# A change to a kernel

A Trainium2 kernel in Tile for eight cores. Each change is traced through the code before it is run; then its result is given, and at the end why.

## The inputs

From the reference program:

~~~python
D_MODEL = 2048
BATCH = 1
SEQ = 256
DEPTH = 1
N_MIXERS = 4
GROUP_WIDTH = D_MODEL // N_MIXERS
N_HEADS_GLA = 4
N_HEADS_GDN = 4
N_POOL_GROUPS = 4
N_HEADS_FOX = 4
HEAD_DIM = GROUP_WIDTH // 4
GLA_KEY_DIM = HEAD_DIM // 2
GLA_GATE_RANK = 16
GLA_GATE_TAU = 16.0
GDN_CONV = 4
POOL_WINDOWS = (2, 4, 8, 16)
POOL_GROUP_DIM = GROUP_WIDTH // N_POOL_GROUPS
CHUNK = 64
FOX_BLOCK = 128
D_FF = 256 * int(math.ceil(8 * D_MODEL / 3 / 256))
FFN_CONV = 3
EPS = 1e-6
IN_SPLITS = (
    N_HEADS_GLA * GLA_KEY_DIM,
    N_HEADS_GLA * GLA_KEY_DIM,
    GROUP_WIDTH,
    GROUP_WIDTH,
    GLA_GATE_RANK,
    3 * GROUP_WIDTH,
    GROUP_WIDTH,
    N_HEADS_GDN,
    N_HEADS_GDN,
    GROUP_WIDTH,
    GROUP_WIDTH,
    GROUP_WIDTH,
    GROUP_WIDTH,
    N_HEADS_FOX,
)
IN_WIDTH = sum(IN_SPLITS)
SPLIT_IDX = tuple(sum(IN_SPLITS[:i + 1]) for i in range(len(IN_SPLITS) - 1))
kernel_name = "hybrid_parallel_heads_block"
~~~

## The kernel

This version passes the check below. Parts that the changes do not touch are left out, as marked.

~~~python
from concourse import mybir
import concourse.bass as bass
import numpy as np
import ml_dtypes
F32 = mybir.dt.float32
BF = mybir.dt.bfloat16
ACT = mybir.ActivationFunctionType
ALU = mybir.AluOpType
AX = mybir.AxisListType
EPS = 1e-6
G8 = [list(range(8))]
def input_shard_spec():
    A = ("core_a", "core_b", "hbm")
    return {
        "w_out": (None, None, A),
        "ffn_w_gate": (None, None, A),
        "ffn_w_up": (None, None, A),
        "ffn_w_down": (None, A, None),
        "ffn_conv_w": (None, None, A),
        "ffn_conv_b": (None, A),
    }
def _consts():
# ... lines 23 to 35 left out
    sel = (j[None, :] - 112) == (i[:, None] % 16)
    late = [sel]
    R, p = i // 16, i % 16
    for tt in range(2):
        for half in range(2):
            m = tt * 64 + (R // 2) * 16 + p
            late.append(((R % 2) == half)[:, None] & (m[:, None] == i[None, :]))
    same = ((i[:, None] // 64) == (i[None, :] // 64)) & ((i[:, None] % 16) == (i[None, :] % 16))
    late.append(same)
    late = np.concatenate([m.astype(np.float32) for m in late], 1)
    pool = np.zeros((4, 128, 384), np.float32)
    t = np.arange(256)
    for gi, win in enumerate((2, 4, 8, 16)):
        M = np.zeros((256, 256), np.float32)
        for tt in range(256):
            lo = max(0, tt - win + 1)
            M[tt, lo:tt + 1] = 1.0 / min(tt + 1, win)
            M[tt, tt] -= 1.0
        MT = M.T
        pool[gi, :, 0:256] = MT[0:128, :]
        pool[gi, :, 256:384] = MT[128:256, 128:256]
    b = ml_dtypes.bfloat16
    return early.astype(b), late.astype(b), pool.astype(b)
def kernel(tc, ins, outs):
    nc = tc.nc
    from contextlib import ExitStack
    with ExitStack() as ctx:
        sb = ctx.enter_context(tc.sbuf_pool(name="sb", bufs=1))
        wk = ctx.enter_context(tc.sbuf_pool(name="wk", bufs=2))
        pp = ctx.enter_context(tc.psum_pool(name="pp", bufs=8))
        ctx.enter_context(tc.manual_schedule(engines={mybir.EngineType.SP}))
        _body(tc, nc, ins, outs, sb, wk, pp)
def _body(tc, nc, ins, outs, sb, wk, pp):
    V, S, GP, PE, SY = nc.vector, nc.scalar, nc.gpsimd, nc.tensor, nc.sync
    pid = nc.partition_id()
    cur_pool = [sb]
    def T(shape, dt=BF, name=None, pool=None, tag=None):
        p = pool if pool is not None else cur_pool[0]
        if tag is not None:
            return p.tile(shape, dt, name=name, tag=tag)
        return p.tile(shape, dt, name=name)
    from contextlib import contextmanager
    @contextmanager
    def scope(name):
        with tc.sbuf_pool(name=name, bufs=1) as p:
            old = cur_pool[0]
            cur_pool[0] = p
            try:
                yield p
            finally:
                cur_pool[0] = old
    early_scope = scope("early")
    ep = early_scope.__enter__()
    cur_pool[0] = sb
    def P(shape, dt=F32, name="ps"):
        return pp.tile(shape, dt, tag="ps", name=name)
    def mm(out, l, r, start=True, stop=True):
        return PE.matmul(out, l, r, start=start, stop=stop)
    early, late, poolc = _consts()
    d_early = nc.inline_tensor(early, name="c_early")
    d_late = nc.inline_tensor(late, name="c_late")
    d_pool = nc.inline_tensor(poolc, name="c_pool")
    crow = T([16, 128], name="crow")
    SY.dma_start(out=crow[:], in_=ins["c"][0].rearrange("(k p) -> k p", p=128))
    cst = T([128, 13 * 128], name="cst")
    SY.dma_start(out=cst[:], in_=d_early[:, :])
    (ident, uinc, ustr, lstr, negu, b16u, b16l, c16u, c16l, c32u, c32l, c64u, c64l) = [cst[:, i * 128:(i + 1) * 128] for i in range(13)]
    wmod = ins["w_mod"][0].rearrange("(k p) n -> p k n", p=128)
    wms = {}
    def load_wm(i):
        wms[i] = T([128, 16, 256], name="wm%d" % i, tag="wm%d" % {1: 0, 0: 1, 2: 0, 4: 1, 3: 2, 5: 3}[i])
        return SY.dma_start(out=wms[i][:], in_=wmod[:, :, bass.ds(pid * 256 + i * 2048, 256)])
    vrow = T([30, 128], name="vrow")
    GP.dma_start(out=vrow[0:16, :], in_=ins["norm_mix"][0].rearrange("(k p) -> k p", p=128))
    for i in range(6):
        GP.dma_start(out=vrow[16 + 2 * i:18 + 2 * i, :], in_=ins["b_mod"][0].rearrange("(k p) -> k p", p=128)[bass.ds(pid * 2 + 16 * i, 2), :])
    GP.dma_start(out=vrow[28:30, :], in_=ins["norm_ffn"][0].rearrange("(k p) -> k p", p=128)[bass.ds(pid * 2, 2), :])
    load_wm(1)
    xt = T([128, 2, 2048], name="xt", pool=ep)
    for tt in range(2):
        SY.dma_start(out=xt[:, tt, :], in_=ins["x"][0, tt * 128:(tt + 1) * 128, :])
    load_wm(0)
    identf = T([128, 128], F32, name="identf")
    V.tensor_copy(identf[:], ident)
    uincf = T([128, 128], F32, name="uincf")
    V.tensor_copy(uincf[:], uinc)
    onesb = T([128, 128], name="onesb")
    GP.memset(onesb[:], 1.0)
    onesf = T([128, 128], F32, name="onesf")
    GP.memset(onesf[:], 1.0)
    mhalf = T([128, 8], F32, name="mhalf")
    GP.memset(mhalf[:], -0.5)
    epsT = T([128, 1], F32, name="epsT")
    GP.memset(epsT[:], EPS)
    cth = T([16, 128], F32, name="cth")
    S.activation(cth[:], crow[:], ACT.Tanh, scale=0.5)
    csr = T([16, 128], F32, name="csr")
    V.scalar_tensor_tensor(out=csr[:], in0=cth[:], scalar=1.0, in1=crow[:], op0=ALU.add, op1=ALU.mult)
    csb = T([16, 128], name="csb")
    V.tensor_scalar(out=csb[:], in0=csr[:], scalar1=0.5, scalar2=None, op0=ALU.mult)
    pc = P([128, 16], BF)
    PE.transpose(pc[:], csb[:], ident[0:16, 0:16])
    cs = T([128, 16], name="cs")
    V.tensor_copy(cs[:], pc[:])
    pv = P([128, 30], BF)
    PE.transpose(pv[:], vrow[:], ident[0:30, 0:30])
    vc = T([128, 30], F32, name="vc")
    V.tensor_copy(vc[:], pv[:])
    def gemv_cols(i):
        pm = P([128, 2])
        for dt in range(2):
            for k in range(16):
                mm(pm[:, dt:dt + 1], wms[i][:, k, dt * 128:(dt + 1) * 128], cs[:, k:k + 1], start=(k == 0), stop=(k == 15))
        o = T([128, 2], F32, name="mod%d" % i)
        V.tensor_tensor(out=o[:], in0=pm[:], in1=vc[:, 16 + 2 * i:18 + 2 * i], op=ALU.add)
        return o
    ssx = T([128, 2], F32, name="ssx")
    junk = T([128, 2048], name="junk", pool=ep)
    xn = T([128, 2, 2048], name="xn", pool=ep)
    rx = T([128, 2], F32, name="rx")
    for tt in range(2):
        S.activation(junk[:], xt[:, tt, :], ACT.Square, accum_out=ssx[:, tt:tt + 1])
    V.tensor_scalar(out=rx[:], in0=ssx[:], scalar1=1.0 / 2048, scalar2=EPS, op0=ALU.mult, op1=ALU.add)
    GP.tensor_tensor(out=rx[:], in0=rx[:], in1=mhalf[:, 0:2], op=ALU.pow)
    for tt in range(2):
        V.tensor_scalar(out=xn[:, tt, :], in0=xt[:, tt, :], scalar1=rx[:, tt:tt + 1], scalar2=None, op0=ALU.mult)
    xT = T([128, 16, 256], name="xT", pool=ep)
    for g in range(4):
        px = P([128, 4, 256], BF)
        for kk in range(4):
            for tt in range(2):
                k = g * 4 + kk
                PE.transpose(px[:, kk, tt * 128:(tt + 1) * 128], xn[:, tt, k * 128:(k + 1) * 128], ident)
        if g % 2 == 0:
            V.tensor_copy(xT[:, g * 4:g * 4 + 4, :], px[:])
        else:
            S.copy(xT[:, g * 4:g * 4 + 4, :], px[:])
    m1 = gemv_cols(1)
    m0 = gemv_cols(0)
    msend = T([128, 4], F32, name="msend")
    V.tensor_copy(msend[:, 0:2], m0[:])
    V.tensor_scalar(out=msend[:, 2:4], in0=m1[:], scalar1=1.0, scalar2=None, op0=ALU.add)
    mall = T([128, 8, 4], F32, name="mall")
    def bcast(dst, src, pat, **kw):
        with tc.collective(replica_groups=G8, shared_outs=[dst], sems=1) as cc:
            (sem,) = cc.sems
            inc = cc.remote_dma_broadcast_einops(dst, src, remote_sem=sem, **pat)
            cc.wait_inc(sem, inc, acquire=[dst])
    bcast(mall[:], msend[:], dict(repeat="R p f -> S p R f"))
    A1 = T([128, 8, 2], F32, name="A1")
    V.tensor_tensor(out=A1[:], in0=mall[:, :, 2:4], in1=vc[:, 0:16].rearrange("p (r d) -> p r d", d=2), op=ALU.mult)
    hT = T([128, 16, 256], name="hT", tag="hT")
    for k in range(16):
        V.tensor_scalar(out=hT[:, k, :], in0=xT[:, k, :], scalar1=A1[:, k // 2, k % 2:k % 2 + 1],
                        scalar2=mall[:, k // 2, k % 2:k % 2 + 1], op0=ALU.mult, op1=ALU.add)
    early_scope.__exit__(None, None, None)
    cur_pool[0] = sb
    wi = T([128, 16, 768], name="wi", tag="wi")
    wsm = T([128, 16, 16], name="wsm")
    win = ins["w_in"][0].rearrange("(k p) n -> p k n", p=128)
    ybuf = T([128, 2, 256], name="ybuf")
    def ldw(c0, n, off):
        SY.dma_start(out=wi[:, :, c0:c0 + n], in_=win[:, :, bass.ds(off, n)])
    def projT(c0, n=128):
        p = P([128, 256])
        for k in range(16):
            mm(p[0:n, :], wi[:, k, c0:c0 + n], hT[:, k, :], start=(k == 0), stop=(k == 15))
        return p
    def projN(c0, n, w=None):
        w = wi if w is None else w
        p = P([128, 2, n])
        for tt in range(2):
            for k in range(16):
                mm(p[:, tt, :], hT[:, k, tt * 128:(tt + 1) * 128], w[:, k, c0:c0 + n], start=(k == 0), stop=(k == 15))
        return p
    def rsq(out, in_, n):
        GP.tensor_tensor(out=out, in0=in_, in1=mhalf[:, 0:n], op=ALU.pow)
    def finish(po, gate, n, cols, y0):
        sq = T([128, n, 128], F32, name="fsq%s" % y0)
        S.activation(sq[:], po[:], ACT.Square)
        ss = T([128, n], F32, name="fss%s" % y0)
        V.reduce_sum(out=ss[:], in_=sq[:], axis=AX.X)
        V.tensor_scalar(out=ss[:], in0=ss[:], scalar1=128 * EPS, scalar2=None, op0=ALU.add)
        rr = T([128, n], F32, name="frr%s" % y0)
        rsq(rr[:], ss[:], n)
        yn = T([128, n, 128], name="fyn%s" % y0)
        pt = P([128, n, 128], BF)
        for j in range(n):
            V.scalar_tensor_tensor(out=yn[:, j, :], in0=po[:, j, :], scalar=rr[:, j:j + 1], in1=gate[:, j, :], op0=ALU.mult, op1=ALU.mult)
            PE.transpose(pt[:, j, :], yn[:, j, :], ident)
        return pt
    def gdn_pool(h):
        ldw_small = SY.dma_start(out=wsm[:, :, 0:8], in_=win[:, :, 3600:3608])
        offs = [1552, 2064, 2576, 3088, 3608]
        for j, o in enumerate(offs):
            ldw(j * 128, 128, h * 128 + o)
        cvr = T([13, 128], name="cvr")
        GP.dma_start(out=cvr[0:12, :], in_=ins["gdn_conv"][0].rearrange("j (s c) -> j s c", s=3)[:, :, bass.ds(h * 128, 128)])
        GP.dma_start(out=cvr[12:13, :], in_=ins["pool_scale"][0:1, bass.ds(h * 128, 128)])
        al = T([128, 2], name="al")
        GP.dma_start(out=al[:, 0:1], in_=ins["gdn_a_log"][0:1, bass.ds(h, 1)].broadcast_to([128, 1]))
        GP.dma_start(out=al[:, 1:2], in_=ins["gdn_dt_bias"][0:1, bass.ds(h, 1)].broadcast_to([128, 1]))
        nw = T([128, 128], name="gnw")
        GP.dma_start(out=nw[:], in_=ins["gdn_norm"][0:1, :].broadcast_to([128, 128]))
        wg = T([128, 128], name="pwg")
        GP.dma_start(out=wg[:], in_=ins["pool_w"][0].rearrange("g c d -> (g c) d")[bass.ds(h * 128, 128), :])
        pmt = T([128, 384], name="pmt")
        GP.dma_start(out=pmt[:], in_=d_pool[:, :, :].rearrange("g c d -> (g c) d")[bass.ds(h * 128, 128), :])
        pcv = P([128, 13], BF)
        PE.transpose(pcv[:], cvr[:], ident[0:13, 0:13])
        cv = T([128, 13], F32, name="cv")
        V.tensor_copy(cv[:], pcv[:])
        dg = T([128, 12, 128], name="dg")
        for j in range(12):
            V.tensor_scalar(out=dg[:, j, :], in0=ident, scalar1=cv[:, j:j + 1], scalar2=None, op0=ALU.mult)
        ealog = T([128, 1], F32, name="ealog")
        S.activation(ealog[:], al[:, 0:1], ACT.Exp)
        alf = T([128, 1], F32, name="alf")
        V.tensor_copy(alf[:], al[:, 1:2])
        nw2 = T([128, 128], F32, name="gnw2")
        V.tensor_scalar(out=nw2[:], in0=nw[:], scalar1=0.5 * 128 ** 0.5, scalar2=None, op0=ALU.mult)
        pba = projN(0, 8, wsm)
        ba = T([128, 2, 8], F32, name="ba")
        V.tensor_copy(ba[:], pba[:])
        bs = T([128, 2], F32, name="bs")
        as_ = T([128, 2], F32, name="as_")
        V.tensor_copy(bs[:].unsqueeze(2), ba[:, :, bass.ds(h, 1)])
        V.tensor_copy(as_[:].unsqueeze(2), ba[:, :, bass.ds(h + 4, 1)])
        sp = T([128, 2], F32, name="sp")
        S.activation(sp[:], as_[:], ACT.Softplus, bias=alf[:])
        g = T([128, 2], F32, name="g")
        V.tensor_scalar(out=g[:], in0=sp[:], scalar1=ealog[:, 0:1], scalar2=-1.0, op0=ALU.mult, op1=ALU.mult)
        bt = T([128, 2], F32, name="bt")
        S.activation(bt[:], bs[:], ACT.Tanh, scale=0.5)
        beta = T([128, 2], F32, name="beta")
        V.tensor_scalar(out=beta[:], in0=bt[:], scalar1=0.5, scalar2=0.5, op0=ALU.mult, op1=ALU.add)
        hbeta = T([128, 2], F32, name="hbeta")
        V.tensor_scalar(out=hbeta[:], in0=beta[:], scalar1=0.5, scalar2=None, op0=ALU.mult)
# ... lines 274 to 277 left out
        for tt in range(2):
# ... lines 279 to 282 left out
        GR = T([128, 2, 128], F32, name="GR")
        V.tensor_copy(GR[:], pg[:])
        tmp = T([128, 2, 128], F32, name="gtmp")
        V.tensor_tensor(out=tmp[:], in0=GR[:], in1=identf[:].unsqueeze(1).broadcast_to([128, 2, 128]), op=ALU.mult)
        gc = T([128, 2], F32, name="gc")
        V.reduce_sum(out=gc[:], in_=tmp[:], axis=AX.X)
        D1 = T([128, 2, 128], F32, name="D1")
        D2 = T([128, 2, 128], F32, name="D2")
        for tt in range(2):
# ... lines 292 to 297 left out
        EG = T([128, 128], name="EG")
# ... lines 299 to 304 left out
        V.tensor_tensor(out=bg[:], in0=egc[:], in1=beta[:, 1:2], op=ALU.mult)
        bc2 = lambda m: m.unsqueeze(1).broadcast_to([128, 2, 128])
        G3 = T([128, 2, 128], F32, name="G3")
        GP.tensor_tensor(out=G3[:], in0=E1[:], in1=bc2(uinc), op=ALU.mult)
        G1 = T([128, 2, 128], F32, name="G1")
        V.tensor_tensor(out=G1[:], in0=E1[:], in1=pb[:], op=ALU.mult)
        V.tensor_tensor(out=G1[:], in0=G1[:], in1=bc2(ustr), op=ALU.mult)
        G2 = T([128, 2, 128], F32, name="G2")
        for tt in range(2):
# ... lines 314 to 327 left out
        V.tensor_tensor(out=sq2[:], in0=s2[:, 0:2, :], in1=s2[:, 0:2, :], op=ALU.mult)
# ... lines 329 to 333 left out
        V.tensor_scalar(out=ssb[:], in0=pss[:], scalar1=4 * EPS, scalar2=None, op0=ALU.add)
# ... lines 335 to 342 left out
        V.tensor_tensor(out=qk[:], in0=s2[:, 0:2, :], in1=prow[:].rearrange("p (s a) t -> p s (a t)", s=2), op=ALU.mult)
# ... lines 344 to 347 left out
        V.scalar_tensor_tensor(out=gate[:], in0=gth[:], scalar=1.0, in1=pgt[:], op0=ALU.add, op1=ALU.mult)
        GP.tensor_tensor(out=gate[:], in0=gate[:], in1=bc2(nw2[:]), op=ALU.mult)
# ... lines 350 to 358 left out
        py = P([128, 256])
# ... lines 360 to 362 left out
        for tt in range(2):
# ... lines 364 to 370 left out
        for tt in range(2):
            S.activation(vb[:, tt, :], pn[:, 2 + tt, :], ACT.Copy, scale=hbeta[:, tt:tt + 1])
        qg = T([128, 128], name="qg")
        GP.tensor_tensor(out=qg[:], in0=qk[:, 0, 128:256], in1=EG[:], op=ALU.mult)
        ML = [None, None]
        AT = T([128, 2, 128], name="AT")
        XY = [None, None]
# ... lines 378 to 383 left out
        for tt in range(2):
# ... lines 385 to 418 left out
        for l in range(3):
            nxy = []
            for tt in range(2):
# ... lines 422 to 433 left out
                V.tensor_tensor(out=x2[:, 0:n, :], in0=xy[tt][:, 0:n, :], in1=pr[:, 2:2 + n, :], op=ALU.subtract)
                nxy.append(x2[:])
            xy = nxy
        X = [xy[tt][:, 0, :] for tt in range(2)]
# ... lines 438 to 440 left out
        vn0 = T([128, 128], name="vn0")
        S.copy(vn0[:], pu0[:])
        pw = P([128, 128])
        mm(pw[:], kbg[:], X[1])
        nwT = T([128, 128], name="nwT")
        V.tensor_scalar(out=nwT[:], in0=pw[:], scalar1=-1.0, scalar2=None, op0=ALU.mult)
        pS = P([128, 128])
        mm(pS[:], kS[:], vn0[:])
        S1 = T([128, 128], name="S1")
        S.copy(S1[:], pS[:])
        mm(po[:, 0, :], AT[:, 0, :], vn0[:])
        pu1 = P([128, 128])
        mm(pu1[:], X[1], vb[:, 1, :], stop=False)
        mm(pu1[:], nwT[:], S1[:], start=False)
        vn1 = T([128, 128], name="vn1")
        S.copy(vn1[:], pu1[:])
        mm(po[:, 1, :], qg[:], S1[:], stop=False)
        mm(po[:, 1, :], AT[:, 1, :], vn1[:], start=False)
        pt = finish(po, gate, 2, None, "g")
        S.copy(ybuf[:, 0, :], pt[:].rearrange("p a b -> p (a b)"))
    def gla(i2):
        SY.dma_start(out=wsm[:], in_=win[:, :, 1536:1552])
        ldw(0, 128, i2 * 128)
        ldw(128, 128, i2 * 128 + 256)
        ldw(256, 256, i2 * 256 + 512)
        ldw(512, 256, i2 * 256 + 1024)
        wlr = T([16, 128], name="wlr")
        GP.dma_start(out=wlr[:], in_=ins["gla_w_lr"][0][:, bass.ds(i2 * 128, 128)])
        blr = T([1, 128], name="blr")
        GP.dma_start(out=blr[:], in_=ins["gla_b_lr"][0:1, bass.ds(i2 * 128, 128)])
        nw = T([128, 128], name="lnw")
        GP.dma_start(out=nw[:], in_=ins["gla_norm"][0:1, :].broadcast_to([128, 128]))
        nw2 = T([128, 128], F32, name="lnw2")
        V.tensor_scalar(out=nw2[:], in0=nw[:], scalar1=0.5 * 128 ** 0.5, scalar2=None, op0=ALU.mult)
        pbl = P([128, 1], BF)
        PE.transpose(pbl[:], blr[:], ident[0:1, 0:1])
        nbl = T([128, 1], F32, name="nbl")
        V.tensor_scalar(out=nbl[:], in0=pbl[:], scalar1=-1.0, scalar2=None, op0=ALU.mult)
        plr = P([16, 256])
        for k in range(16):
            mm(plr[:], wsm[:, k, :], hT[:, k, :], start=(k == 0), stop=(k == 15))
        lr = T([16, 256], name="lr")
        S.copy(lr[:], plr[:])
        pz = P([128, 256])
        mm(pz[:], wlr[:], lr[:])
        sp = T([128, 256], F32, name="lsp")
        S.activation(sp[:], pz[:], ACT.Softplus, scale=-1.0, bias=nbl[:])
        ones256 = T([128, 256], F32, name="ones256")
        V.memset(ones256[:], 1.0)
        C = T([128, 256], F32, name="C")
        V.tensor_tensor_scan(out=C[:], data0=ones256[:], data1=sp[:], initial=0.0, op0=ALU.mult, op1=ALU.add)
        Eq = T([128, 384], F32, name="Eq")
        Cb = C[:].rearrange("p (b s) -> p b s", s=32)
        mid = Cb[:, :, 15:16]
        V.tensor_tensor(out=Eq[:, 0:256].rearrange("p (b s) -> p b s", s=32), in0=Cb, in1=mid.broadcast_to([128, 8, 32]), op=ALU.subtract)
        V.tensor_scalar(out=Eq[:, 256:384], in0=C[:, 128:256], scalar1=C[:, 127:128], scalar2=None, op0=ALU.subtract)
        V.tensor_scalar(out=Eq[:, 0:256], in0=Eq[:, 0:256], scalar1=-960.0, scalar2=None, op0=ALU.max)
# ... lines 498 to 501 left out
        V.tensor_scalar(out=Ek[:, 8, :], in0=C[:, 0:128], scalar1=C[:, 127:128], scalar2=None, op0=ALU.subtract)
# ... lines 503 to 513 left out
        V.tensor_tensor(out=qh[:, 0:256], in0=Eqb[:, 0:256], in1=qT[:], op=ALU.mult)
        V.tensor_tensor(out=qh[:, 256:384], in0=Eqb[:, 256:384], in1=qT[:, 128:256], op=ALU.mult)
        kh = T([128, 9, 128], name="kh")
        for tt in range(2):
            V.tensor_tensor(out=kh[:, tt * 4:tt * 4 + 4, :], in0=Ekb[:, tt * 4:tt * 4 + 4, :],
                            in1=kT[:, tt * 128:(tt + 1) * 128].unsqueeze(1).broadcast_to([128, 4, 128]), op=ALU.mult)
        V.tensor_tensor(out=kh[:, 8, :], in0=Ekb[:, 8, :], in1=kT[:, 0:128], op=ALU.mult)
        pvv = projN(256, 256)
        vv = T([128, 2, 256], name="lv")
        S.copy(vv[:], pvv[:])
        pg = projN(512, 256)
        gth = T([128, 2, 256], F32, name="lgth")
        S.activation(gth[:], pg[:], ACT.Tanh, scale=0.5)
        gate = T([128, 4, 128], F32, name="lgate")
        for u in range(2):
            V.scalar_tensor_tensor(out=gate[:, 2 * u:2 * u + 2, :], in0=gth[:, :, u * 128:(u + 1) * 128], scalar=1.0, in1=pg[:, :, u * 128:(u + 1) * 128], op0=ALU.add, op1=ALU.mult)
        GP.tensor_tensor(out=gate[:], in0=gate[:], in1=nw2[:].unsqueeze(1).broadcast_to([128, 4, 128]), op=ALU.mult)
        po = P([128, 4, 128], name="lpo")
        for u in range(2):
# ... lines 533 to 538 left out
            at = T([128, 3, 128], name="lat%d" % u)
            V.tensor_tensor(out=at[:, 0:2, :], in0=pa[:, 0:2, :], in1=uinc.unsqueeze(1).broadcast_to([128, 2, 128]), op=ALU.mult)
            S.copy(at[:, 2, :], pa[:, 2, :])
            vs = slice(u * 128, (u + 1) * 128)
            mm(po[:, 2 * u, :], at[:, 0, :], vv[:, 0, vs])
            mm(po[:, 2 * u + 1, :], at[:, 2, :], vv[:, 0, vs], stop=False)
            mm(po[:, 2 * u + 1, :], at[:, 1, :], vv[:, 1, vs], start=False)
        pt = finish(po, gate, 4, None, "l")
        S.copy(ybuf[:].rearrange("p a b -> p (a b)"), pt[:].rearrange("p a b -> p (a b)"))
    def fox(i2):
        SY.dma_start(out=wsm[:, :, 0:4], in_=win[:, :, 5656:5660])
        ldw(0, 256, i2 * 256 + 4120)
        ldw(256, 256, i2 * 256 + 4632)
        ldw(512, 256, i2 * 256 + 5144)
        fb = T([128, 4], name="fb")
        GP.dma_start(out=fb[:], in_=ins["fox_f_bias"][0:1, :].broadcast_to([128, 4]))
        pf = projN(0, 4, wsm)
        ff = T([128, 2, 4], F32, name="ff")
        V.tensor_tensor(out=ff[:], in0=pf[:], in1=fb[:].unsqueeze(1).broadcast_to([128, 2, 4]), op=ALU.add)
        fs = T([128, 2, 2], F32, name="fs")
        V.tensor_copy(fs[:], ff[:, :, bass.ds(i2 * 2, 2)])
        sp = T([128, 2, 2], F32, name="fsp")
        S.activation(sp[:], fs[:], ACT.Softplus, scale=-1.0)
        spb = T([128, 4, 128], F32, name="spb")
        for u in range(2):
            for tt in range(2):
                V.tensor_scalar(out=spb[:, u * 2 + tt, :], in0=onesf[:], scalar1=sp[:, tt, u:u + 1], scalar2=None, op0=ALU.mult)
        qT, kT = [], []
        for u in range(2):
            p = projT(u * 128)
            q = T([128, 256], name="fq%d" % u)
            S.activation(q[:], p[:], ACT.Copy, scale=128 ** -0.5)
            qT.append(q)
            p = projT(256 + u * 128)
            q = T([128, 256], name="fk%d" % u)
            V.tensor_copy(q[:], p[:])
            kT.append(q)
        pvv = projN(512, 256)
        vv = T([128, 2, 256], name="fv")
        S.copy(vv[:], pvv[:])
        for u in range(2):
            pT = T([128, 3, 128], name="fpT%d" % u)
            ptp = P([128, 3, 128], BF)
            for qt in range(2):
# ... lines 583 to 586 left out
                if qt == 1:
                    mm(pl[:, 128:256], spb[:, u * 2, :], onesf[:], start=False, stop=False)
                    mm(pl[:, 128:256], spb[:, u * 2 + 1, :], uincf[:], start=False, stop=False)
                mm(pl[:, n - 128:n], ident, negu, start=False)
# ... lines 591 to 599 left out
                if qt == 0:
                    PE.transpose(ptp[:, 0, :], pe[:, 0:128], ident)
                else:
                    PE.transpose(ptp[:, 1, :], pe[:, 0:128], ident)
                    PE.transpose(ptp[:, 2, :], pe[:, 128:256], ident)
            V.tensor_copy(pT[:], ptp[:])
            po = P([128, 256])
# ... lines 607 to 609 left out
            mm(po[:, 128:256], vv[:, 1, vs], pT[:, 2, :], start=False)
            S.copy(ybuf[:, u, :], po[:])
    with tc.If(pid < 4) as c1:
        with scope("armG"):
            gdn_pool(pid % 4)
    with c1.Else():
        with tc.If(pid < 6) as c2:
            with scope("armL"):
                gla(pid % 2)
        with c2.Else():
            with scope("armF"):
                fox(pid % 2)
    wo = T([128, 16, 256], name="wo")
    load_wm(2)
    SY.dma_start(out=wo[:], in_=ins["w_out"][0].rearrange("(k p) n -> p k n", p=128))
    xo = T([128, 2, 256], name="xo")
    SY.dma_start(out=xo[:], in_=ins["x"][0].rearrange("(tt p) n -> p tt n", p=128)[:, :, bass.ds(pid * 256, 256)])
    load_wm(4)
    load_wm(3)
    cwr = T([24, 128], name="cwr")
    V.memset(cwr[:], 0.0)
    for j in range(3):
        GP.dma_start(out=cwr[6 * j:6 * j + 5, :], in_=ins["ffn_conv_w"][0][j, 0:640].rearrange("(n p) -> n p", p=128))
        GP.dma_start(out=cwr[6 * j + 5:6 * j + 6, 0:64], in_=ins["ffn_conv_w"][0][j:j + 1, 640:704])
    GP.dma_start(out=cwr[18:23, :], in_=ins["ffn_conv_b"][0][0:640].rearrange("(n p) -> n p", p=128))
    GP.dma_start(out=cwr[23:24, 0:64], in_=ins["ffn_conv_b"][0:1, 640:704])
    lt = T([128, 240 + 5 * 128], name="lt")
    SY.dma_start(out=lt[:], in_=d_late[:, :])
    b5 = T([1, 256], name="b5")
    GP.dma_start(out=b5[:], in_=ins["b_mod"][0:1, bass.ds(pid * 256 + 5 * 2048, 256)])
    wg = T([128, 16, 704], name="wg")
    wu = T([128, 16, 704], name="wu")
    wd = T([128, 6, 2048], name="wd", tag="wi")
    gsrc = ins["ffn_w_gate"][0].rearrange("(k p) n -> p k n", p=128)
    usrc = ins["ffn_w_up"][0].rearrange("(k p) n -> p k n", p=128)
    for k0 in range(0, 16, 4):
        SY.dma_start(out=wg[:, k0:k0 + 4, :], in_=gsrc[:, k0:k0 + 4, :])
        SY.dma_start(out=wu[:, k0:k0 + 4, :], in_=usrc[:, k0:k0 + 4, :])
    for k in range(5):
        SY.dma_start(out=wd[:, k, :], in_=ins["ffn_w_down"][0, k * 128:(k + 1) * 128, :])
    SY.dma_start(out=wd[0:64, 5, :], in_=ins["ffn_w_down"][0, 640:704, :])
    load_wm(5)
    nfb = T([128, 512], name="nfb")
    for tt in range(2):
        for q in range(4):
            GP.dma_start(out=nfb[tt * 64 + q * 16:tt * 64 + q * 16 + 16, :], in_=ins["norm_final"][q * 512:(q + 1) * 512].unsqueeze(0).broadcast_to([16, 512]))
    post_scope = scope("post")
    post_scope.__enter__()
    yall = T([128, 8, 2, 256], name="yall")
    bcast(yall[:], ybuf[:], dict(repeat="R p a f -> S p R a f"))
    m2 = gemv_cols(2)
    m4 = gemv_cols(4)
    m3 = gemv_cols(3)
    A2 = T([128, 2], F32, name="A2")
    V.scalar_tensor_tensor(out=A2[:], in0=m4[:], scalar=1.0, in1=vc[:, 28:30], op0=ALU.add, op1=ALU.mult)
    pxo = P([128, 2, 256], BF)
    for dt in range(2):
        for tt in range(2):
            PE.transpose(pxo[:, dt, tt * 128:(tt + 1) * 128], xo[:, tt, dt * 128:(dt + 1) * 128], ident)
    xoT = T([128, 2, 256], name="xoT")
    V.tensor_copy(xoT[:], pxo[:])
    korder = [(4 + r, 8 + r) for r in range(4)] + [(0, 1), (2, 3)] + [(12, 13), (14, 15)]
    pw = P([128, 2, 256])
    for dt in range(2):
        n = 0
        for r in range(8):
            for a in range(2):
                mm(pw[:, dt, :], wo[:, korder[r][a], dt * 128:(dt + 1) * 128], yall[:, r, a, :], start=(n == 0), stop=(n == 15))
                n += 1
    x1 = T([128, 2, 256], F32, name="x1")
    for dt in range(2):
        V.scalar_tensor_tensor(out=x1[:, dt, :], in0=pw[:, dt, :], scalar=m2[:, dt:dt + 1], in1=xoT[:, dt, :], op0=ALU.mult, op1=ALU.add)
    xs = T([128, 2, 258], name="xs")
    for dt in range(2):
        V.tensor_scalar(out=xs[:, dt, 0:256], in0=x1[:, dt, :], scalar1=A2[:, dt:dt + 1], scalar2=None, op0=ALU.mult)
        V.tensor_copy(xs[:, dt, 256:257], m3[:, dt:dt + 1])
        V.tensor_copy(xs[:, dt, 257:258], m3[:, dt:dt + 1])
    x1q = T([128, 2, 256], name="x1q")
    S.activation(x1q[:], x1[:], ACT.Square)
# ... lines 689 to 691 left out
    for tt in range(2):
        for dt in range(2):
            mm(pss[:, tt:tt + 1], x1q[:, dt, tt * 128:(tt + 1) * 128], onesb[:, 0:1], start=(dt == 0), stop=(dt == 1))
    ssr = T([128, 2], F32, name="ssr")
    V.tensor_copy(ssr[:], pss[:])
# ... lines 697 to 699 left out
    for tt in range(2):
        for dt in range(2):
            PE.transpose(px1[:, tt, dt * 128:(dt + 1) * 128], x1[:, dt, tt * 128:(tt + 1) * 128], identf[:])
    x1n = T([128, 512], name="x1n")
    V.tensor_copy(x1n[:], px1[:].rearrange("p a b -> p (a b)"))
# ... lines 705 to 709 left out
    r5 = T([1, 256], name="r5")
    V.tensor_tensor(out=r5[:], in0=pr5[:], in1=b5[:], op=ALU.add)
    r5all = T([1, 8, 256], name="r5all")
    bcast(r5all[:], r5[:], dict(repeat="R p f -> S p R f"))
    g2b = T([128, 2048], name="g2b")
    for q in range(4):
        p = P([128, 512])
        mm(p[:], onesb[0:1, :], r5all[:].rearrange("p a b -> p (a b)")[:, q * 512:(q + 1) * 512])
        S.copy(g2b[:, q * 512:(q + 1) * 512], p[:])
    pcw = P([128, 24], BF)
    PE.transpose(pcw[:], cwr[:], ident[0:24, 0:24])
    cw = T([128, 24], F32, name="cw")
    V.tensor_copy(cw[:], pcw[:])
    sw = T([128, 6], F32, name="sw")
    V.tensor_tensor(out=sw[:], in0=cw[:, 0:6], in1=cw[:, 6:12], op=ALU.add)
    V.tensor_tensor(out=sw[:], in0=sw[:], in1=cw[:, 12:18], op=ALU.add)
    rs2 = T([128, 2], F32, name="rs2")
    V.reduce_sum(out=rs2[:], in_=ssall[:].rearrange("p r t -> p t r"), axis=AX.X)
    V.tensor_scalar(out=rs2[:], in0=rs2[:], scalar1=1.0 / 2048, scalar2=EPS, op0=ALU.mult, op1=ALU.add)
    rsq(rs2[:], rs2[:], 2)
    prs = P([128, 256])
    drs = T([128, 2, 128], F32, name="drs")
    for tt in range(2):
        V.tensor_scalar(out=drs[:, tt, :], in0=identf[:], scalar1=rs2[:, tt:tt + 1], scalar2=None, op0=ALU.mult)
        mm(prs[:, tt * 128:(tt + 1) * 128], onesf[:], drs[:, tt, :])
    rst = T([128, 256], F32, name="rst")
    V.tensor_copy(rst[:], prs[:])
    actT = T([128, 6, 256], name="actT")
    for f in range(6):
        m = 128 if f < 5 else 64
        pgt = P([128, 257])
        pup = P([128, 257])
        for (pt_, w) in ((pgt, wg), (pup, wu)):
            for k in range(16):
                mm(pt_[0:m, :], w[:, k, f * 128:f * 128 + m], hall[:, k // 2, k % 2, 0:257], start=(k == 0), stop=(k == 15))
        gp = wk.tile([128, 258], F32, name="gp")
        V.tensor_tensor(out=gp[0:m, 2:258], in0=pgt[0:m, 0:256], in1=rst[0:m, :], op=ALU.mult)
        bgu = wk.tile([128, 2], F32, name="bgu")
        V.tensor_copy(bgu[0:m, 0:1], pgt[0:m, 256:257])
        V.tensor_copy(bgu[0:m, 1:2], pup[0:m, 256:257])
        V.tensor_scalar(out=gp[0:m, 0:2], in0=bgu[0:m, 0:1].broadcast_to([m, 2]), scalar1=-1.0, scalar2=None, op0=ALU.mult)
        bb = wk.tile([128, 1], F32, name="bb")
        V.scalar_tensor_tensor(out=bb[0:m], in0=bgu[0:m, 0:1], scalar=sw[0:m, f:f + 1], in1=cw[0:m, 18 + f:19 + f], op0=ALU.mult, op1=ALU.add)
        t1 = wk.tile([128, 256], F32, name="t1")
        V.tensor_scalar(out=t1[0:m], in0=gp[0:m, 0:256], scalar1=cw[0:m, f:f + 1], scalar2=None, op0=ALU.mult)
        V.scalar_tensor_tensor(out=t1[0:m], in0=gp[0:m, 1:257], scalar=cw[0:m, 6 + f:7 + f], in1=t1[0:m], op0=ALU.mult, op1=ALU.add)
        V.scalar_tensor_tensor(out=t1[0:m], in0=gp[0:m, 2:258], scalar=cw[0:m, 12 + f:13 + f], in1=t1[0:m], op0=ALU.mult, op1=ALU.add)
        sl = wk.tile([128, 256], F32, name="sl")
        S.activation(sl[0:m], t1[0:m], ACT.Silu, bias=bb[0:m])
        uu = wk.tile([128, 256], F32, name="uu")
        V.tensor_tensor(out=uu[0:m], in0=pup[0:m, 0:256], in1=rst[0:m, :], op=ALU.mult)
        V.scalar_tensor_tensor(out=actT[0:m, f, :], in0=uu[0:m], scalar=bgu[0:m, 1:2], in1=sl[0:m], op0=ALU.add, op1=ALU.mult)
    pbuf = T([128, 2, 2048], name="pbuf")
    recv = T([128, 2, 2048], name="recv")
    for tt in range(2):
        ps = []
        for q in range(4):
            p = P([128, 512])
            for f in range(6):
                m = 128 if f < 5 else 64
                mm(p[:], actT[0:m, f, tt * 128:(tt + 1) * 128], wd[0:m, f, q * 512:(q + 1) * 512], start=(f == 0), stop=(f == 5))
            V.tensor_tensor(out=pbuf[:, tt, q * 512:(q + 1) * 512], in0=p[:], in1=g2b[:, q * 512:(q + 1) * 512], op=ALU.mult)
        bcast(recv[:, tt, :], pbuf[:, tt, :], dict(rearrange="R (S p) f -> S (R p) f"))
    pf = P([128, 512])
    for tt in range(2):
        for half in range(2):
            j = tt * 2 + half
            sel2 = lt[:, 240 + j * 128:240 + (j + 1) * 128]
            if tt == 0:
                mm(pf[:, half * 256:(half + 1) * 256], sel2, x1r[:, 0:256], start=(half == 0), stop=False)
            else:
                mm(pf[:, half * 256:(half + 1) * 256], sel2, x1r[:, 256:512], start=False, stop=False)
    for tt in range(2):
        for q in range(4):
            c = tt * 4 + q
            mm(pf[:], lt[:, 112 - 16 * c:240 - 16 * c], recv[:, tt, q * 512:(q + 1) * 512], start=False, stop=(c == 7))
    fsq = T([128, 512], F32, name="fsq")
    fss = T([128, 1], F32, name="fss")
    S.activation(fsq[:], pf[:], ACT.Square, accum_out=fss[:])
    samef = T([128, 128], F32, name="samef")
    V.tensor_copy(samef[:], lt[:, 240 + 512:240 + 640])
    pfs = P([128, 1])
    mm(pfs[:], samef[:], fss[:])
    fr = T([128, 1], F32, name="fr")
    S.activation(fr[:], pfs[:], ACT.Ln, scale=1.0 / 2048, bias=epsT[:])
    S.activation(fr[:], fr[:], ACT.Exp, scale=-0.5)
    ot = T([128, 512], name="ot")
    V.scalar_tensor_tensor(out=ot[:], in0=pf[:], scalar=fr[:, 0:1], in1=nfb[:], op0=ALU.mult, op1=ALU.mult)
# ... lines 798 to 800 left out
    for tt in range(2):
# ... lines 802 to 806 left out
~~~

## The check

Each version is built for the chip and then run in the instruction-level simulator with its race detector on. The run must end, and the outputs must be finite and agree with the reference within bounds. A version can fail by a data race, a semaphore race, a deadlock, NaN or inf, wrong values, a read of memory that it has not written, or a refusal by the build. The simulator fills memory that was never written with NaN and refuses most reads of bytes that still belong to an earlier tile. Tile gives a tile its slot at its first write; tiles of one tag take their slots in the order in which the code first writes them, while other ready work may be reordered; a deadlock over slots is found when the kernel is built.

## Change 1, to the kernel above

~~~diff
--- before.py
+++ after.py
@@ -42,6 +42,7 @@
             late.append(((R % 2) == half)[:, None] & (m[:, None] == i[None, :]))
     same = ((i[:, None] // 64) == (i[None, :] // 64)) & ((i[:, None] % 16) == (i[None, :] % 16))
     late.append(same)
+    late.append(((i[None, :] // 16) % 4) == i[:, None])
     late = np.concatenate([m.astype(np.float32) for m in late], 1)
     pool = np.zeros((4, 128, 384), np.float32)
     t = np.arange(256)
@@ -63,7 +64,7 @@
         sb = ctx.enter_context(tc.sbuf_pool(name="sb", bufs=1))
         wk = ctx.enter_context(tc.sbuf_pool(name="wk", bufs=2))
         pp = ctx.enter_context(tc.psum_pool(name="pp", bufs=8))
-        ctx.enter_context(tc.manual_schedule(engines={mybir.EngineType.SP}))
+        ctx.enter_context(tc.manual_schedule(engines={mybir.EngineType.SP, mybir.EngineType.Pool}))
         _body(tc, nc, ins, outs, sb, wk, pp)
 def _body(tc, nc, ins, outs, sb, wk, pp):
     V, S, GP, PE, SY = nc.vector, nc.scalar, nc.gpsimd, nc.tensor, nc.sync
@@ -98,35 +99,36 @@
     crow = T([16, 128], name="crow")
     SY.dma_start(out=crow[:], in_=ins["c"][0].rearrange("(k p) -> k p", p=128))
     cst = T([128, 13 * 128], name="cst")
-    SY.dma_start(out=cst[:], in_=d_early[:, :])
+    SY.dma_start(out=cst[:, 0:128], in_=d_early[:, 0:128])
     (ident, uinc, ustr, lstr, negu, b16u, b16l, c16u, c16l, c32u, c32l, c64u, c64l) = [cst[:, i * 128:(i + 1) * 128] for i in range(13)]
     wmod = ins["w_mod"][0].rearrange("(k p) n -> p k n", p=128)
     wms = {}
     def load_wm(i):
         wms[i] = T([128, 16, 256], name="wm%d" % i, tag="wm%d" % {1: 0, 0: 1, 2: 0, 4: 1, 3: 2, 5: 3}[i])
         return SY.dma_start(out=wms[i][:], in_=wmod[:, :, bass.ds(pid * 256 + i * 2048, 256)])
-    vrow = T([30, 128], name="vrow")
-    GP.dma_start(out=vrow[0:16, :], in_=ins["norm_mix"][0].rearrange("(k p) -> k p", p=128))
-    for i in range(6):
-        GP.dma_start(out=vrow[16 + 2 * i:18 + 2 * i, :], in_=ins["b_mod"][0].rearrange("(k p) -> k p", p=128)[bass.ds(pid * 2 + 16 * i, 2), :])
-    GP.dma_start(out=vrow[28:30, :], in_=ins["norm_ffn"][0].rearrange("(k p) -> k p", p=128)[bass.ds(pid * 2, 2), :])
+    vrow = T([18, 128], name="vrow")
     load_wm(1)
+    SY.dma_start(out=vrow[0:16, :], in_=ins["norm_mix"][0].rearrange("(k p) -> k p", p=128))
+    brow = T([6, 256], name="brow")
+    SY.dma_start(out=brow[:], in_=ins["b_mod"][0].rearrange("(i n) -> i n", i=6)[:, bass.ds(pid * 256, 256)])
+    SY.dma_start(out=vrow[16:18, :], in_=ins["norm_ffn"][0].rearrange("(k p) -> k p", p=128)[bass.ds(pid * 2, 2), :])
     xt = T([128, 2, 2048], name="xt", pool=ep)
     for tt in range(2):
         SY.dma_start(out=xt[:, tt, :], in_=ins["x"][0, tt * 128:(tt + 1) * 128, :])
     load_wm(0)
+    SY.dma_start(out=cst[:, 128:1664], in_=d_early[:, 128:1664])
     identf = T([128, 128], F32, name="identf")
     V.tensor_copy(identf[:], ident)
     uincf = T([128, 128], F32, name="uincf")
     V.tensor_copy(uincf[:], uinc)
     onesb = T([128, 128], name="onesb")
-    GP.memset(onesb[:], 1.0)
+    V.memset(onesb[:], 1.0)
     onesf = T([128, 128], F32, name="onesf")
-    GP.memset(onesf[:], 1.0)
+    V.memset(onesf[:], 1.0)
     mhalf = T([128, 8], F32, name="mhalf")
-    GP.memset(mhalf[:], -0.5)
+    V.memset(mhalf[:], -0.5)
     epsT = T([128, 1], F32, name="epsT")
-    GP.memset(epsT[:], EPS)
+    V.memset(epsT[:], EPS)
     cth = T([16, 128], F32, name="cth")
     S.activation(cth[:], crow[:], ACT.Tanh, scale=0.5)
     csr = T([16, 128], F32, name="csr")
@@ -138,7 +140,9 @@
     cs = T([128, 16], name="cs")
     V.tensor_copy(cs[:], pc[:])
     pv = P([128, 30], BF)
-    PE.transpose(pv[:], vrow[:], ident[0:30, 0:30])
+    PE.transpose(pv[:, 0:18], vrow[:], ident[0:18, 0:18])
+    for dt in range(2):
+        PE.transpose(pv[:, 18 + 6 * dt:24 + 6 * dt], brow[:, dt * 128:(dt + 1) * 128], ident[0:6, 0:6])
     vc = T([128, 30], F32, name="vc")
     V.tensor_copy(vc[:], pv[:])
     def gemv_cols(i):
@@ -147,7 +151,7 @@
             for k in range(16):
                 mm(pm[:, dt:dt + 1], wms[i][:, k, dt * 128:(dt + 1) * 128], cs[:, k:k + 1], start=(k == 0), stop=(k == 15))
         o = T([128, 2], F32, name="mod%d" % i)
-        V.tensor_tensor(out=o[:], in0=pm[:], in1=vc[:, 16 + 2 * i:18 + 2 * i], op=ALU.add)
+        V.tensor_tensor(out=o[:], in0=pm[:], in1=vc[:, 18:30].rearrange("p (d i) -> p i d", i=6)[:, i, :], op=ALU.add)
         return o
     ssx = T([128, 2], F32, name="ssx")
     junk = T([128, 2048], name="junk", pool=ep)
@@ -225,22 +229,24 @@
             PE.transpose(pt[:, j, :], yn[:, j, :], ident)
         return pt
     def gdn_pool(h):
-        ldw_small = SY.dma_start(out=wsm[:, :, 0:8], in_=win[:, :, 3600:3608])
+        SY.dma_start(out=wsm[:, :, 0:8], in_=win[:, :, 3600:3608])
+        cvr = T([13, 128], name="cvr", pool=sb)
+        al = T([128, 2], name="al", pool=sb)
+        nw = T([128, 128], name="gnw", pool=sb)
+        wg = T([128, 128], name="pwg", pool=sb)
+        pmt = T([128, 384], name="pmt", pool=sb)
         offs = [1552, 2064, 2576, 3088, 3608]
-        for j, o in enumerate(offs):
-            ldw(j * 128, 128, h * 128 + o)
-        cvr = T([13, 128], name="cvr")
-        GP.dma_start(out=cvr[0:12, :], in_=ins["gdn_conv"][0].rearrange("j (s c) -> j s c", s=3)[:, :, bass.ds(h * 128, 128)])
-        GP.dma_start(out=cvr[12:13, :], in_=ins["pool_scale"][0:1, bass.ds(h * 128, 128)])
-        al = T([128, 2], name="al")
-        GP.dma_start(out=al[:, 0:1], in_=ins["gdn_a_log"][0:1, bass.ds(h, 1)].broadcast_to([128, 1]))
-        GP.dma_start(out=al[:, 1:2], in_=ins["gdn_dt_bias"][0:1, bass.ds(h, 1)].broadcast_to([128, 1]))
-        nw = T([128, 128], name="gnw")
-        GP.dma_start(out=nw[:], in_=ins["gdn_norm"][0:1, :].broadcast_to([128, 128]))
-        wg = T([128, 128], name="pwg")
-        GP.dma_start(out=wg[:], in_=ins["pool_w"][0].rearrange("g c d -> (g c) d")[bass.ds(h * 128, 128), :])
-        pmt = T([128, 384], name="pmt")
-        GP.dma_start(out=pmt[:], in_=d_pool[:, :, :].rearrange("g c d -> (g c) d")[bass.ds(h * 128, 128), :])
+        for j in (1, 0, 2, 3, 4):
+            ldw(j * 128, 128, h * 128 + offs[j])
+            if j == 1:
+                SY.dma_start(out=cvr[0:12, :], in_=ins["gdn_conv"][0].rearrange("j (s c) -> j s c", s=3)[:, :, bass.ds(h * 128, 128)])
+                SY.dma_start(out=cvr[12:13, :], in_=ins["pool_scale"][0:1, bass.ds(h * 128, 128)])
+                SY.dma_start(out=al[:, 0:1], in_=ins["gdn_a_log"][0:1, bass.ds(h, 1)].broadcast_to([128, 1]))
+                SY.dma_start(out=al[:, 1:2], in_=ins["gdn_dt_bias"][0:1, bass.ds(h, 1)].broadcast_to([128, 1]))
+            if j == 3:
+                SY.dma_start(out=nw[:], in_=ins["gdn_norm"][0:1, :].broadcast_to([128, 128]))
+                SY.dma_start(out=wg[:], in_=ins["pool_w"][0].rearrange("g c d -> (g c) d")[bass.ds(h * 128, 128), :])
+                SY.dma_start(out=pmt[:], in_=d_pool[:, :, :].rearrange("g c d -> (g c) d")[bass.ds(h * 128, 128), :])
         pcv = P([128, 13], BF)
         PE.transpose(pcv[:], cvr[:], ident[0:13, 0:13])
         cv = T([128, 13], F32, name="cv")
@@ -464,12 +470,12 @@
         ldw(128, 128, i2 * 128 + 256)
         ldw(256, 256, i2 * 256 + 512)
         ldw(512, 256, i2 * 256 + 1024)
-        wlr = T([16, 128], name="wlr")
-        GP.dma_start(out=wlr[:], in_=ins["gla_w_lr"][0][:, bass.ds(i2 * 128, 128)])
-        blr = T([1, 128], name="blr")
-        GP.dma_start(out=blr[:], in_=ins["gla_b_lr"][0:1, bass.ds(i2 * 128, 128)])
-        nw = T([128, 128], name="lnw")
-        GP.dma_start(out=nw[:], in_=ins["gla_norm"][0:1, :].broadcast_to([128, 128]))
+        wlr = T([16, 128], name="wlr", pool=sb)
+        SY.dma_start(out=wlr[:], in_=ins["gla_w_lr"][0][:, bass.ds(i2 * 128, 128)])
+        blr = T([1, 128], name="blr", pool=sb)
+        SY.dma_start(out=blr[:], in_=ins["gla_b_lr"][0:1, bass.ds(i2 * 128, 128)])
+        nw = T([128, 128], name="lnw", pool=sb)
+        SY.dma_start(out=nw[:], in_=ins["gla_norm"][0:1, :].broadcast_to([128, 128]))
         nw2 = T([128, 128], F32, name="lnw2")
         V.tensor_scalar(out=nw2[:], in0=nw[:], scalar1=0.5 * 128 ** 0.5, scalar2=None, op0=ALU.mult)
         pbl = P([128, 1], BF)
@@ -550,8 +556,8 @@
         ldw(0, 256, i2 * 256 + 4120)
         ldw(256, 256, i2 * 256 + 4632)
         ldw(512, 256, i2 * 256 + 5144)
-        fb = T([128, 4], name="fb")
-        GP.dma_start(out=fb[:], in_=ins["fox_f_bias"][0:1, :].broadcast_to([128, 4]))
+        fb = T([128, 4], name="fb", pool=sb)
+        SY.dma_start(out=fb[:], in_=ins["fox_f_bias"][0:1, :].broadcast_to([128, 4]))
         pf = projN(0, 4, wsm)
         ff = T([128, 2, 4], F32, name="ff")
         V.tensor_tensor(out=ff[:], in0=pf[:], in1=fb[:].unsqueeze(1).broadcast_to([128, 2, 4]), op=ALU.add)
@@ -628,15 +634,14 @@
     load_wm(3)
     cwr = T([24, 128], name="cwr")
     V.memset(cwr[:], 0.0)
-    for j in range(3):
-        GP.dma_start(out=cwr[6 * j:6 * j + 5, :], in_=ins["ffn_conv_w"][0][j, 0:640].rearrange("(n p) -> n p", p=128))
-        GP.dma_start(out=cwr[6 * j + 5:6 * j + 6, 0:64], in_=ins["ffn_conv_w"][0][j:j + 1, 640:704])
-    GP.dma_start(out=cwr[18:23, :], in_=ins["ffn_conv_b"][0][0:640].rearrange("(n p) -> n p", p=128))
-    GP.dma_start(out=cwr[23:24, 0:64], in_=ins["ffn_conv_b"][0:1, 640:704])
-    lt = T([128, 240 + 5 * 128], name="lt")
+    SY.dma_start(out=cwr[0:15, :], in_=ins["ffn_conv_w"][0][:, 0:640].rearrange("j (n p) -> j n p", p=128))
+    SY.dma_start(out=cwr[15:18, 0:64], in_=ins["ffn_conv_w"][0][:, 640:704])
+    SY.dma_start(out=cwr[18:23, :], in_=ins["ffn_conv_b"][0][0:640].rearrange("(n p) -> n p", p=128))
+    SY.dma_start(out=cwr[23:24, 0:64], in_=ins["ffn_conv_b"][0:1, 640:704])
+    lt = T([128, 240 + 6 * 128], name="lt")
     SY.dma_start(out=lt[:], in_=d_late[:, :])
     b5 = T([1, 256], name="b5")
-    GP.dma_start(out=b5[:], in_=ins["b_mod"][0:1, bass.ds(pid * 256 + 5 * 2048, 256)])
+    SY.dma_start(out=b5[:], in_=ins["b_mod"][0:1, bass.ds(pid * 256 + 5 * 2048, 256)])
     wg = T([128, 16, 704], name="wg")
     wu = T([128, 16, 704], name="wu")
     wd = T([128, 6, 2048], name="wd", tag="wi")
@@ -649,10 +654,8 @@
         SY.dma_start(out=wd[:, k, :], in_=ins["ffn_w_down"][0, k * 128:(k + 1) * 128, :])
     SY.dma_start(out=wd[0:64, 5, :], in_=ins["ffn_w_down"][0, 640:704, :])
     load_wm(5)
-    nfb = T([128, 512], name="nfb")
-    for tt in range(2):
-        for q in range(4):
-            GP.dma_start(out=nfb[tt * 64 + q * 16:tt * 64 + q * 16 + 16, :], in_=ins["norm_final"][q * 512:(q + 1) * 512].unsqueeze(0).broadcast_to([16, 512]))
+    nfr = T([4, 512], name="nfr")
+    SY.dma_start(out=nfr[:], in_=ins["norm_final"].rearrange("(q f) -> q f", q=4))
     post_scope = scope("post")
     post_scope.__enter__()
     yall = T([128, 8, 2, 256], name="yall")
@@ -661,7 +664,7 @@
     m4 = gemv_cols(4)
     m3 = gemv_cols(3)
     A2 = T([128, 2], F32, name="A2")
-    V.scalar_tensor_tensor(out=A2[:], in0=m4[:], scalar=1.0, in1=vc[:, 28:30], op0=ALU.add, op1=ALU.mult)
+    V.scalar_tensor_tensor(out=A2[:], in0=m4[:], scalar=1.0, in1=vc[:, 16:18], op0=ALU.add, op1=ALU.mult)
     pxo = P([128, 2, 256], BF)
     for dt in range(2):
         for tt in range(2):
@@ -721,8 +724,13 @@
     cw = T([128, 24], F32, name="cw")
     V.tensor_copy(cw[:], pcw[:])
     sw = T([128, 6], F32, name="sw")
-    V.tensor_tensor(out=sw[:], in0=cw[:, 0:6], in1=cw[:, 6:12], op=ALU.add)
-    V.tensor_tensor(out=sw[:], in0=sw[:], in1=cw[:, 12:18], op=ALU.add)
+    V.tensor_tensor(out=sw[:, 0:5], in0=cw[:, 0:5], in1=cw[:, 5:10], op=ALU.add)
+    V.tensor_tensor(out=sw[:, 0:5], in0=sw[:, 0:5], in1=cw[:, 10:15], op=ALU.add)
+    V.tensor_tensor(out=sw[:, 5:6], in0=cw[:, 15:16], in1=cw[:, 16:17], op=ALU.add)
+    V.tensor_tensor(out=sw[:, 5:6], in0=sw[:, 5:6], in1=cw[:, 17:18], op=ALU.add)
+    def tap(j, f, m):
+        c = 5 * j + f if f < 5 else 15 + j
+        return cw[0:m, c:c + 1]
     rs2 = T([128, 2], F32, name="rs2")
     V.reduce_sum(out=rs2[:], in_=ssall[:].rearrange("p r t -> p t r"), axis=AX.X)
     V.tensor_scalar(out=rs2[:], in0=rs2[:], scalar1=1.0 / 2048, scalar2=EPS, op0=ALU.mult, op1=ALU.add)
@@ -751,14 +759,18 @@
         bb = wk.tile([128, 1], F32, name="bb")
         V.scalar_tensor_tensor(out=bb[0:m], in0=bgu[0:m, 0:1], scalar=sw[0:m, f:f + 1], in1=cw[0:m, 18 + f:19 + f], op0=ALU.mult, op1=ALU.add)
         t1 = wk.tile([128, 256], F32, name="t1")
-        V.tensor_scalar(out=t1[0:m], in0=gp[0:m, 0:256], scalar1=cw[0:m, f:f + 1], scalar2=None, op0=ALU.mult)
-        V.scalar_tensor_tensor(out=t1[0:m], in0=gp[0:m, 1:257], scalar=cw[0:m, 6 + f:7 + f], in1=t1[0:m], op0=ALU.mult, op1=ALU.add)
-        V.scalar_tensor_tensor(out=t1[0:m], in0=gp[0:m, 2:258], scalar=cw[0:m, 12 + f:13 + f], in1=t1[0:m], op0=ALU.mult, op1=ALU.add)
+        V.tensor_scalar(out=t1[0:m], in0=gp[0:m, 0:256], scalar1=tap(0, f, m), scalar2=None, op0=ALU.mult)
+        V.scalar_tensor_tensor(out=t1[0:m], in0=gp[0:m, 1:257], scalar=tap(1, f, m), in1=t1[0:m], op0=ALU.mult, op1=ALU.add)
+        V.scalar_tensor_tensor(out=t1[0:m], in0=gp[0:m, 2:258], scalar=tap(2, f, m), in1=t1[0:m], op0=ALU.mult, op1=ALU.add)
         sl = wk.tile([128, 256], F32, name="sl")
         S.activation(sl[0:m], t1[0:m], ACT.Silu, bias=bb[0:m])
         uu = wk.tile([128, 256], F32, name="uu")
         V.tensor_tensor(out=uu[0:m], in0=pup[0:m, 0:256], in1=rst[0:m, :], op=ALU.mult)
         V.scalar_tensor_tensor(out=actT[0:m, f, :], in0=uu[0:m], scalar=bgu[0:m, 1:2], in1=sl[0:m], op0=ALU.add, op1=ALU.mult)
+    pnf = P([128, 512])
+    mm(pnf[:], lt[0:4, 880:1008], nfr[:])
+    nfb = T([128, 512], name="nfb")
+    S.copy(nfb[:], pnf[:])
     pbuf = T([128, 2, 2048], name="pbuf")
     recv = T([128, 2, 2048], name="recv")
     for tt in range(2):
~~~

### Trace

**1. The hunks.**
- `_consts`: appends a 128-column mask to `late`.
- `kernel`: Pool joins SP in `manual_schedule`.
- Prologue: `cst` is loaded in two parts, `vrow` shrinks to 18 rows, `brow[6,256]` is new, the small loads go to SP, and four memsets move to V.
- `pv`: one transpose becomes three. `gemv_cols` reads the bias by a strided view.
- `gdn_pool`, `gla`, `fox`: small loads go to SP, with their tiles in `sb`. The `ldw` order is 1,0,2,3,4.
- `cwr`: new row layout, loaded by SP. `lt` grows to 1008 columns and `b5` goes to SP.
- `nfb`: eight broadcasts become `nfr[4,512]` plus a matmul into the new PSUM tile `pnf`.
- `A2` reads `vc[:,16:18]`; `sw` is split and `tap` is new.

**2. `late` and `lt`.** Is the offset 880 right? `sel` is compared with `j - 112`, and the tile's constant 240 is its width. The four half selectors take 512 columns, reaching 752, and `same` takes 128, reaching 880, which agrees with `240 + 512:240 + 640`. The new mask is 880:1008 and `lt` is 240+768 = 1008 wide. The definitions of `i` and `j` are left out, but the old masks use `i` as 128 indices on both axes. Older slices of `lt` all end at or below 880, so they keep their contents.

**3. The `nfb` matmul.** `lt[0:4, 880:1008]` is K=4, M=128; `nfr[:]` is K=4, N=512. Both are bf16 and start at partition 0. Output row m is the sum over q of ((m//16)%4 == q)·nfr[q]. Row 0 gives q=0, row 40 gives 40//16=2, row 64 gives 4%4=0, row 127 gives 7%4=3. The old DMA wrote q to `tt*64+q*16` onward, the same map. One product is by 1 and the rest by 0, so bf16 values come through exactly in fp32 and return to bf16 unchanged. The output is 512 fp32, one bank, and the default `start=True` clears the old written-bits. `nfr` is fully written by one DMA. `nfb` is now written by `S.copy` before `ot`, its reader. It is exact.

**4. The PSUM slots.** Does `pnf` starve the eight slots of tag "ps"? Just before it, the loop takes `pgt` and `pup` per f, twelve tiles, each finished by the V reads of its own trip. `pnf` is read by the very next `S.copy`. After it come four `p` tiles per tt, each consumed at once. No tile is held across eight later first writes, so `pnf` does not starve the eight slots.

**5. `vrow`, `brow`, `pv`.** `vrow[0:16]` and `[16:18]` cover all 18 rows; `brow` is one whole write. `b_mod[0]` has 12288 values, so `(i n)` with i=6 gives n=2048, and `ds(pid*256,256)` ends at 2048 for pid 7. The transposes write columns 0:18, 18:24 and 24:30, all 30. Would bf16 transposes damage neighbours? The Trainium skill's PSUM page says a 2-byte transpose writes pairs as 4-byte words; starts are bytes 0, 36 and 48 and counts 18, 6 and 6, so every pair is an aligned word. The page adds that a transpose clears the bank's bits; nothing accumulates in this tile. The identity blocks 18×18 and 6×6 match the input partitions.

**6. Readers of `vc`.** Column 18+6d+i holds b_mod[i·2048 + pid·256 + d·128 + p]. The view `p (d i) -> p i d` at i gives columns 18+i and 24+i: for i=1, 19 and 25; for i=4, 22 and 28. The old rows 16+2i+d came from block pid·2+16i+d, the same values. `A1` reads 0:16, unchanged; `A2` reads 16:18, now `norm_ffn`. A reader in a left-out line would be unseen; printed readers agree.

**7. Split `cst`.** `ident` is columns 0:128, loaded first; the other 12·128 columns, 128:1664, follow. `uincf` reads 128:256 and so depends on the second DMA. Every column is written once before its reader. SP waits on no V work between them, so no cycle forms.

**8. `cwr` and taps.** `ffn_conv_w` is sharded to 5632/8 = 704 columns. The first DMA takes [3,5,128] into rows 0:15 in order j·5+n; the second takes [3,64] into 15:18. The old `gdn_conv` DMA also merged two outer dims into the partition rows, with row order j·3+s. The bias rows 18:23 and 23 stay. `tap(1,0)` is 5, `tap(2,4)` is 14, `tap(0,5)` is 15, `tap(2,5)` is 17. `sw[:,0:5]` adds 0:5, 5:10, 10:15; `sw[:,5:6]` adds 15, 16, 17. The memset fills the tail columns, and the tail trip uses only m=64. All three old tap reads were replaced.

**9. SP waiting on V.** The `cwr` DMAs on SP need `V.memset(cwr[:], 0.0)`, so in-order SP stalls there. Does V wait for a later SP load before that memset? The memset has no input and an unshared slot, and V's preceding arm work needs only loads that SP issued earlier. The stall can delay the weight loads behind it; it closes no cycle.

**10. Pool in code order.** Could a Pool instruction wait on work that needs a later Pool instruction? Printed Pool work is `rx` pow, G3, gate, `qg`, `rsq`; each takes inputs produced earlier in the text. `mhalf` comes from V memset before all. Code order is a consistent order for these data edges. The GPSIMD page warns that consecutive Pool instructions do not order the cores; these Pool ops read the partitions they write, and Tile still supplies waits. Collective issue runs in the same code order on all eight cores, outside the arms. How the builder places it is not printed.

**11. Arm tiles in `sb`.** Do names collide? `cvr`, `al`, `gnw`, `pwg`, `pmt`, `wlr`, `blr`, `lnw`, `fb` differ from the printed `sb` names; the FFN tile is `wg` while this one is `pwg`. Writers precede readers: `cvr` is loaded at j==1 and `nw`, `wg`, `pmt` at j==3, before `PE.transpose(pcv...)`. The permutation keeps column j·128 with `offs[j]`. `wi` and `wsm` are also `sb` tiles first written inside an arm. Growth is about 2.5 KiB plus 1 KiB; the full total cannot be formed.

**12. DMA legality on SP.** HWDGE cannot cast. The moved sources share bf16 tiles with the old loads, and the printed lines do not give their dtypes; weights, `x` and `c` already reach bf16 tiles by SP. `d_pool` is built as bf16. No moved load transposes or accumulates, and stride-0 sources may repeat. Destinations step partitions in dim 0 only.

**13. Weighing.** No printed line gives a fault. The riskiest access is the relocated `cwr` layout with its new readers, closed by `c = 5 * j + f if f < 5 else 15 + j`. Residual doubt lies in Pool's manual order around collectives, outer-pool tiles born inside an `If`, and unseen dtypes. The forecast is a pass.

Verdict before the run: it passes the check (chance of passing: 79 in 100).

### Result

The version passed the check.

## Why change 1 passed

A near version read memory that it had not written, or went out of bounds:

~~~text
concourse.bass_interp.WorkerFailure: Worker process crashed during simulation: 1 (exit code 1), 2 (exit code 1), 3 (exit code 1), 4 (exit code 1), 5 (exit code 1), 6 (exit code 1), 7 (exit code 1), 8 (exit code 1)
Worker 1 raised ValueError: vrow_119: access pattern [[256, 6], [1, 256]] at element offset 2048, with 2-byte elements, spans bytes [0, 512) of each partition, counted from the tensor's first byte there, but the tensor's bytes there are [0, 256). On trn2 a run past the end does not wrap into the next partition: it lands on whatever is allocated after the tensor in the same one. Keep the access inside the tensor, or allocate one tensor that covers the whole range
[cut]
~~~

From that version to this one (the hunks that bear on the fault; one other is left out):

~~~diff
--- before.py
+++ after.py
@@ -107,9 +107,10 @@
         wms[i] = T([128, 16, 256], name="wm%d" % i, tag="wm%d" % {1: 0, 0: 1, 2: 0, 4: 1, 3: 2, 5: 3}[i])
         return SY.dma_start(out=wms[i][:], in_=wmod[:, :, bass.ds(pid * 256 + i * 2048, 256)])
-    vrow = T([30, 128], name="vrow")
+    vrow = T([18, 128], name="vrow")
     load_wm(1)
     SY.dma_start(out=vrow[0:16, :], in_=ins["norm_mix"][0].rearrange("(k p) -> k p", p=128))
-    SY.dma_start(out=vrow[16:28, :].rearrange("(i r d) p -> i r d p", i=6, r=1), in_=ins["b_mod"][0].rearrange("(i r d p) -> i r d p", p=128, d=2, r=8)[:, bass.ds(pid, 1)])
-    SY.dma_start(out=vrow[28:30, :], in_=ins["norm_ffn"][0].rearrange("(k p) -> k p", p=128)[bass.ds(pid * 2, 2), :])
+    brow = T([6, 256], name="brow")
+    SY.dma_start(out=brow[:], in_=ins["b_mod"][0].rearrange("(i n) -> i n", i=6)[:, bass.ds(pid * 256, 256)])
+    SY.dma_start(out=vrow[16:18, :], in_=ins["norm_ffn"][0].rearrange("(k p) -> k p", p=128)[bass.ds(pid * 2, 2), :])
     xt = T([128, 2, 2048], name="xt", pool=ep)
     for tt in range(2):
@@ -140,5 +141,7 @@
     V.tensor_copy(cs[:], pc[:])
     pv = P([128, 30], BF)
-    PE.transpose(pv[:], vrow[:], ident[0:30, 0:30])
+    PE.transpose(pv[:, 0:18], vrow[:], ident[0:18, 0:18])
+    for dt in range(2):
+        PE.transpose(pv[:, 18 + 6 * dt:24 + 6 * dt], brow[:, dt * 128:(dt + 1) * 128], ident[0:6, 0:6])
     vc = T([128, 30], F32, name="vc")
     V.tensor_copy(vc[:], pv[:])
@@ -149,5 +152,5 @@
                 mm(pm[:, dt:dt + 1], wms[i][:, k, dt * 128:(dt + 1) * 128], cs[:, k:k + 1], start=(k == 0), stop=(k == 15))
         o = T([128, 2], F32, name="mod%d" % i)
-        V.tensor_tensor(out=o[:], in0=pm[:], in1=vc[:, 16 + 2 * i:18 + 2 * i], op=ALU.add)
+        V.tensor_tensor(out=o[:], in0=pm[:], in1=vc[:, 18:30].rearrange("p (d i) -> p i d", i=6)[:, i, :], op=ALU.add)
         return o
     ssx = T([128, 2], F32, name="ssx")
~~~

The place most likely to break is the bias load that replaces six two-row DMAs with one. The DMA page gives the rule, and the message states its second half: on the SBUF side partitions come from dim 0 alone, and a run past the end of a tensor's row does not wrap into the next partition.

The near version viewed `vrow[16:28, :]` as `"(i r d) p -> i r d p"` with `i=6`, so `d` stepped from one partition to the next inside a later dim. The message prints `[[256, 6], [1, 256]]` at offset 2048, which is 16 rows of 128. Each of six entries steps two rows and then runs 256 elements, 512 bytes, in a row of 256 bytes. The second half of each run would land after the tensor in the same partition, not in the next row.

`brow = T([6, 256], name="brow")` gives each block one partition with a 512-byte row, so the same 256-element run stays inside. The split into column halves moves to `PE.transpose`, which reads `brow[:, dt * 128:(dt + 1) * 128]` and writes `pv` columns 18 to 23 and 24 to 29. The view `p (d i) -> p i d` then picks columns 18+i and 24+i, the same bias values as before.

On a chip. No chip run of this version is shown, and a pass in the simulator leaves that open.

The trace in hindsight. The forecast was right. Steps 5, 6 and 12 decided it: whole writes of `brow`, the column map of `vc`, and "Destinations step partitions in dim 0 only", which is the rule the near version broke. The trace did not tie that rule to `brow` and ranked the `cwr` layout as riskiest.

Step 11 is false in its total: "about 2.5 KiB plus 1 KiB". The nine arm tiles hold 2,316 bytes per partition, `brow` adds 512, `lt` adds 256, and `nfr` takes the 1,024 that `nfb` held in `sb` while `nfb` moves to `post`: 4,108 bytes before padding.

The result settles, for the simulator, Pool's manual order, the outer-pool tiles first written in an arm, and the dtypes. Steps 6 and 10 rested partly on left-out lines.

To carry over. When several small loads are merged into one DMA, check that the SBUF side steps partitions in dim 0 only and that each run fits the tile's own row; if not, reshape the tile so that one block is one partition.
